# A change to a kernel

A Trainium2 kernel in Tile. Each change is traced through the code before it is run; then its result is given, and at the end why.

## The inputs

From the reference program:

~~~python
D_MODEL = 1024
BATCH = 1
SEQ = 1024
DEPTH = 1
ATT_HEADS = 8
HEAD_DIM = 64
D_ATT = ATT_HEADS * HEAD_DIM
Q_BLOCK = 128
ATT_SCALE = HEAD_DIM ** -0.5
FORGET_BIAS_MEAN = 2.0
D_CONV = 256
CONV_WIDTH = 31
POOL_WINDOWS = (2, 4, 8, 16)
N_POOL = len(POOL_WINDOWS)
POOL_GROUP = 64
D_POOL = N_POOL * POOL_GROUP
D_MIX = D_ATT + D_CONV + D_POOL
D_IN = 3 * D_ATT + ATT_HEADS + 2 * D_CONV + D_POOL
D_FF = 2816
FFN_CONV_WIDTH = 3
EPS = 1e-6
NEG = -1e30
kernel_name = 'hybrid_fox_conformer_pool_block'
_drawn_inputs = setup_inputs
def setup_inputs(seed: int = 0) -> dict:
    key = jax.random.key(seed)
    ks = jax.random.split(key, 20)
    f32 = jnp.float32
    L = DEPTH
    def nrm(k, shape, scale):
        return jax.random.normal(k, shape, f32) * scale
    return {
        'x': nrm(ks[0], (BATCH, SEQ, D_MODEL), 1.0),
        'norm1_g': 1.0 + nrm(ks[1], (L, D_MODEL), 0.02),
        'w_in': nrm(ks[2], (L, D_MODEL, D_IN), D_MODEL ** -0.5),
        'b_f': FORGET_BIAS_MEAN + nrm(ks[3], (L, ATT_HEADS), 0.5),
        'q_norm_g': 1.0 + nrm(ks[4], (L, HEAD_DIM), 0.02),
        'k_norm_g': 1.0 + nrm(ks[5], (L, HEAD_DIM), 0.02),
        'conv_dw_w': nrm(ks[6], (L, CONV_WIDTH, D_CONV), CONV_WIDTH ** -0.5),
        'conv_dw_b': nrm(ks[7], (L, D_CONV), 0.02),
        'conv_ln_g': 1.0 + nrm(ks[8], (L, D_CONV), 0.02),
        'conv_ln_b': nrm(ks[9], (L, D_CONV), 0.02),
        'conv_pw_w': nrm(ks[10], (L, D_CONV, D_CONV), D_CONV ** -0.5),
        'pool_w': nrm(ks[11], (L, N_POOL, POOL_GROUP, POOL_GROUP), POOL_GROUP ** -0.5),
        'pool_scale': 1.0 + nrm(ks[12], (L, D_POOL), 0.1),
        'w_out': nrm(ks[13], (L, D_MIX, D_MODEL), D_MIX ** -0.5),
        'norm2_g': 1.0 + nrm(ks[14], (L, D_MODEL), 0.02),
        'w_up': nrm(ks[15], (L, D_MODEL, 2 * D_FF), D_MODEL ** -0.5),
        'ffn_dw_w': nrm(ks[16], (L, FFN_CONV_WIDTH, 2 * D_FF), FFN_CONV_WIDTH ** -0.5),
        'w_down': nrm(ks[17], (L, D_FF, D_MODEL), D_FF ** -0.5),
    }
def setup_inputs(seed=0):
    import zlib
    import numpy as np
    out = dict(_drawn_inputs(seed))
    spreads = {}
    factors = {'norm1_g': 3.933,
     'q_norm_g': 8.0,
     'k_norm_g': 8.0,
     'conv_dw_b': 4.931,
     'conv_ln_g': 26.554,
     'conv_ln_b': 24.68,
     'norm2_g': 4.339}
    for name, (base, spread) in spreads.items():
        noise = np.random.default_rng([zlib.crc32(name.encode()), seed]).standard_normal(out[name].shape)
        drawn = base * np.exp(spread * noise) if base else spread * noise
        out[name] = __import__('jax').numpy.asarray(drawn.astype(out[name].dtype))
    for name, factor in factors.items():
        out[name] = (out[name] * factor).astype(out[name].dtype)
    return out
~~~

## The kernel

This version passes the check below.

~~~python
from contextlib import ExitStack
import concourse.bass as bass
import concourse.tile as tile
from concourse import mybir
from concourse.masks import make_identity
from concourse._compat import with_exitstack
F32 = mybir.dt.float32
F32R = mybir.dt.float32r
BF16 = mybir.dt.bfloat16
AF = mybir.ActivationFunctionType
ALU = mybir.AluOpType
AX = mybir.AxisListType
PSUM = bass.MemoryType.PSUM
P = 128
S = 1024
D = 1024
NT = S // P
KT = D // P
H = 8
DH = 64
D_IN = 2312
C_V, C_A, C_B, C_P = 1024, 1544, 1800, 2056
D_FF = 2816
NF = D_FF // P
CW = 31
PAD = CW - 1
EPS = 1e-6
BIG = 1e30
PC_G1, PC_CB, PC_LG, PC_LB, PC_PS = 0, 8, 10, 12, 14
PC_QG, PC_KG, PC_DW, PC_FW, PC_BF = 16, 17, 18, 80, 212
PC_N = 220
@with_exitstack
def tile_hybrid_block(ctx: ExitStack, tc: tile.TileContext, x: bass.AP, xT: bass.AP, prm: bass.AP,
                      g2: bass.AP, w_in: bass.AP, conv_pw: bass.AP, pool_w: bass.AP, w_out: bass.AP,
                      w_up: bass.AP, w_down: bass.AP, out: bass.AP):
    nc = tc.nc
    left = dict(side="left")
    right = dict(side="right")
    def split(dst_hi, dst_lo, src, lo=None):
        nc.scalar.copy(out=dst_hi, in_=src)
        (lo or nc.vector).tensor_tensor(out=dst_lo, in0=src, in1=dst_hi.bitcast(F32), op=ALU.subtract)
    def mm3(ps, a_hi, a_lo, b_hi, b_lo, first, last):
        nc.tensor.matmul(ps, a_hi, b_hi, start=first, stop=False)
        nc.tensor.matmul(ps, a_hi, b_lo, start=False, stop=False)
        nc.tensor.matmul(ps, a_lo, b_hi, start=False, stop=last)
    const = ctx.enter_context(tc.tile_pool(name="const", bufs=1, **left))
    mxa = ctx.enter_context(tc.tile_pool(name="mxa", bufs=2, **left))
    s8 = ctx.enter_context(tc.tile_pool(name="s8", bufs=6, **right))
    par = const.tile([P, PC_N], F32, name="par")
    nc.sync.dma_start(out=par, in_=prm)
    def pc(col):
        return par[:, col:col + 1]
    ident = const.tile([P, P], F32, name="ident")
    make_identity(nc, ident)
    sel = const.tile([64, H], F32R, name="sel")
    nc.vector.tensor_tensor(out=sel, in0=ident[0:64, 0:8], in1=ident[0:64, 32:40], op=ALU.add)
    ident_b = const.tile([P, P], BF16, name="ident_b")
    nc.vector.tensor_copy(out=ident_b, in_=ident)
    mask_b = const.tile([P, P], BF16, name="mask_b")
    nc.gpsimd.memset(mask_b, 0.0)
    nc.gpsimd.affine_select(out=mask_b, in_=mask_b, pattern=[[-1, P]], compare_op=ALU.is_ge, fill=BIG, base=0,
                            channel_multiplier=1)
    nhalf = const.tile([P, H], F32, name="nhalf")
    nc.vector.memset(nhalf, -0.5)
    nqg = const.tile([P, 1], F32, name="nqg")
    nc.vector.tensor_scalar(out=nqg, in0=pc(PC_QG), scalar1=-(DH ** -0.5), scalar2=None, op0=ALU.mult)
    def rsqrt(dst, ss, n, cols):
        nc.gpsimd.tensor_scalar(out=dst, in0=ss, scalar1=1.0 / n, scalar2=EPS, op0=ALU.mult, op1=ALU.add)
        nc.gpsimd.tensor_tensor(out=dst, in0=dst, in1=nhalf[:, 0:cols], op=ALU.pow)
    cum_ctx = ExitStack()
    cumx = cum_ctx.enter_context(tc.tile_pool(name="cump", bufs=1, **right)).tile([64, S], F32R, name="cumx")
    rstd = const.tile([P, NT], F32, name="rstd")
    pa = ExitStack()
    hp = pa.enter_context(tc.tile_pool(name="hp", bufs=1, **left))
    wp = pa.enter_context(tc.tile_pool(name="wp", bufs=16, **left))
    tp_ = pa.enter_context(tc.tile_pool(name="tp_", bufs=3, **left))
    pa2 = ExitStack()
    rp = pa2.enter_context(tc.tile_pool(name="rp", bufs=4, **right))
    sp = pa2.enter_context(tc.tile_pool(name="sp", bufs=2, **right))
    pmm = pa.enter_context(tc.tile_pool(name="pmm", bufs=6, space=PSUM))
    ptp = pa.enter_context(tc.tile_pool(name="ptp", bufs=2, space=PSUM))
    def raw(shape, name):
        t = rp.tile([P, 1056], F32, name=name, tag="raw")
        return t[0:shape[0], 0:shape[1]]
    def mmps():
        return pmm.tile([P, 512], F32, name="mm", tag="mm")
    def tpps():
        return ptp.tile([P, 512], F32, name="tp", tag="tp")
    hT = [[hp.tile([P, S], F32R, name=f"h{p}_{k}") for k in range(KT)] for p in "hl"]
    hhi, hlo = hT
    def load_xT(k):
        xr = raw((P, S), "xr")
        if k > 0:
            nc.sync.dma_start(out=xr, in_=xT[k * P:(k + 1) * P, :])
        for half in range(2):
            sl = slice(half * 512, half * 512 + 512)
            if k == 0:
                nc.sync.dma_start(out=xr[:, sl], in_=xT[0:P, sl])
            nc.scalar.activation(out=hhi[k][:, sl], in_=xr[:, sl], func=AF.Copy, scale=pc(PC_G1 + k))
            nc.vector.scalar_tensor_tensor(out=hlo[k][:, sl], in0=xr[:, sl], scalar=pc(PC_G1 + k),
                                           in1=hhi[k][:, sl].bitcast(F32), op0=ALU.mult, op1=ALU.subtract)
    wt = {}
    def load_w(k, c0, widths, lo=None):
        n = sum(widths)
        wr = raw((P, n), "wr")
        nc.sync.dma_start(out=wr, in_=w_in[k * P:(k + 1) * P, c0:c0 + n])
        o = 0
        for w in widths:
            t = wp.tile([P, 2, 264], F32R, name="w", tag="w")
            split(t[:, 0, 0:w], t[:, 1, 0:w], wr[:, o:o + w], lo)
            wt[(c0 + o, k)] = t
            o += w
    mcp = [mxa.tile([P, 4, 512], F32, name=f"mcp{g}", tag="mx") for g in range(2)]
    u = s8.tile([P, 2, 1056], F32, name="u", tag="s8")
    acc = s8.tile([P, 2, 1056], F32, name="acc", tag="s8")
    vv = [s8.tile([P, 2112], F32, name=f"v{i}", tag="s8")[:, 0:2048].rearrange("p (t c) -> p t c", t=NT)
          for i in range(2)]
    rb = s8.tile([P, 2112], F32, name="rb", tag="s8")[:, 0:S]
    put = s8.tile([P, 2, 1056], F32, name="pu", tag="s8")
    xst = [v.rearrange("p t c -> p (t c)")[:, a * D:(a + 1) * D] for v in vv for a in range(2)]
    pd = sp.tile([P, 2, 16], F32, name="pd", bufs=1)
    pw_hl = sp.tile([P, 2, 2, P], F32R, name="pw_hl", bufs=1)
    cw_hl = sp.tile([P, 2, 2, 256], F32R, name="cw_hl", bufs=1)
    fgt = sp.tile([P, NT, H], F32, name="fgt", bufs=1)
    nc.vector.memset(u[:, :, 0:PAD], 0.0)
    feats = [("b", 0), ("a", 0), ("b", 1), ("a", 1), ("p", 0), ("p", 1)]
    c_of = {"a": C_A, "b": C_B, "p": C_P}
    def feat_mm(ps, f, k, half):
        kind, i = f
        t = wt[(c_of[kind], k)]
        sl = slice(half * 512, half * 512 + 512)
        ws = slice(i * P, (i + 1) * P)
        mm3(ps, t[:, 0, ws], t[:, 1, ws], hhi[k][:, sl], hlo[k][:, sl], k == 0, k == KT - 1)
    def feat_evac(pss, f, half):
        kind, i = f
        sl = slice(half * 512, half * 512 + 512)
        if kind == "b":
            ub = u[:, i, PAD + half * 512:PAD + half * 512 + 512]
            nc.vector.tensor_tensor(out=ub, in0=pss, in1=rb[:, sl], op=ALU.mult)
            nc.scalar.activation(out=ub, in_=ub, func=AF.Sigmoid)
        if kind == "a":
            ua = u[:, i, PAD + half * 512:PAD + half * 512 + 512]
            ar = raw((P, 512), "ar")
            nc.vector.tensor_tensor(out=ar, in0=pss, in1=rb[:, sl], op=ALU.mult)
            nc.gpsimd.tensor_tensor(out=ua, in0=ar, in1=ua, op=ALU.mult)
        else:
            nc.vector.tensor_tensor(out=pu[i][:, 16 + half * 512:528 + half * 512], in0=pss, in1=rb[:, sl],
                                    op=ALU.mult)
    def x_stats(t):
        xt = xst[t % 4]
        nc.sync.dma_start(out=xt, in_=x[t * P:(t + 1) * P, :])
        nc.scalar.activation(out=xt, in_=xt, func=AF.Square, accum_out=ssq[:, t:t + 1])
    ones = sp.tile([P, P], F32, name="ones", bufs=1)
    nc.vector.memset(ones, 1.0)
    ssq = sp.tile([P, NT], F32, name="ssq", bufs=1)
    pu = []
    def row_bcast(half):
        ts = slice(half * 4, half * 4 + 4)
        rsqrt(rstd[:, ts], ssq[:, ts], D, 4)
        dg = acc[:, half, 0:512]
        for j in range(4):
            nc.vector.tensor_scalar(out=dg[:, j * P:(j + 1) * P], in0=ident,
                                    scalar1=rstd[:, half * 4 + j:half * 4 + j + 1], scalar2=None, op0=ALU.mult)
        ps = tpps()
        nc.tensor.matmul(ps, ones, dg, start=True, stop=True)
        nc.vector.tensor_copy(out=rb[:, half * 512:half * 512 + 512], in_=ps)
    def pool_work():
        pos = sp.tile([P, 16], F32, name="pos", bufs=1)
        nc.gpsimd.iota(pos, pattern=[[1, 16]], base=1, channel_multiplier=0,
                       allow_small_or_imprecise_dtypes=True)
        invw = sp.tile([P, 2], F32, name="invw", bufs=1)
        for g, w in enumerate((2, 4, 8, 16)):
            rows = slice((g % 2) * 64, (g % 2) * 64 + 64)
            nc.vector.tensor_scalar(out=pd[rows, g // 2, :], in0=pos[rows], scalar1=float(w), scalar2=None,
                                    op0=ALU.min)
            nc.vector.memset(invw[rows, g // 2:g // 2 + 1], 1.0 / w)
        nc.vector.reciprocal(out=pd, in_=pd)
        for i in range(2):
            cur = pu[i]
            for s in range(2 if i == 0 else 4):
                sh = 1 << s
                last = s == (1 if i == 0 else 3)
                nxt = raw((P, 1056), "pn")
                nc.vector.memset(nxt[:, 0:16], 0.0)
                rows = slice(64, P) if last else slice(0, P)
                nc.gpsimd.tensor_tensor(out=nxt[rows, 16:16 + S], in0=cur[rows, 16:16 + S],
                                        in1=cur[rows, 16 - sh:16 - sh + S], op=ALU.add)
                if last:
                    nc.vector.tensor_copy(out=nxt[0:64, 16:16 + S], in_=cur[0:64, 16:16 + S])
                cur = nxt
                yield
            ui = pu[i][:, 16:16 + S]
            m16 = sp.tile([P, 16], F32, name="m16")
            nc.vector.tensor_tensor(out=m16, in0=cur[:, 16:32], in1=pd[:, i, :], op=ALU.mult)
            nc.vector.tensor_tensor(out=m16, in0=m16, in1=ui[:, 0:16], op=ALU.subtract)
            d = raw((P, S), "d")
            nc.vector.scalar_tensor_tensor(out=d, in0=cur[:, 16:16 + S], scalar=invw[:, i:i + 1], in1=ui,
                                           op0=ALU.mult, op1=ALU.subtract)
            nc.vector.tensor_copy(out=d[:, 0:16], in_=m16)
            yield
            for half in range(2):
                dhl = sp.tile([P, 2, 512], F32R, name="dhl", tag="shl")
                split(dhl[:, 0], dhl[:, 1], d[:, half * 512:half * 512 + 512])
                ps = tpps()
                mm3(ps, pw_hl[:, 0, i, :], pw_hl[:, 1, i, :], dhl[:, 0], dhl[:, 1], True, True)
                nc.vector.tensor_scalar(out=mcp[half][:, 2 + i, :], in0=ps, scalar1=pc(PC_PS + i), scalar2=None,
                                        op0=ALU.mult)
                yield
    def taps(c):
        for half in range(2):
            o = half * 512
            a = acc[:, c, o:o + 512]
            nc.vector.tensor_scalar(out=a, in0=u[:, c, o:o + 512], scalar1=pc(PC_DW + c * CW),
                                    scalar2=pc(PC_CB + c), op0=ALU.mult, op1=ALU.add)
            yield
            for j in range(1, CW):
                nc.vector.scalar_tensor_tensor(out=a, in0=u[:, c, o + j:o + j + 512],
                                               scalar=pc(PC_DW + c * CW + j), in1=a, op0=ALU.mult, op1=ALU.add)
                yield
    def conv_tail(half):
        o = half * 512
        yt = raw((P, S), "y").rearrange("p (t c) -> p t c", t=4)
        for t in range(4):
            ps = tpps()
            for c in range(2):
                nc.tensor.transpose(out=ps[:, c * P:(c + 1) * P], in_=acc[:, c, o + t * P:o + (t + 1) * P],
                                    identity=ident)
            st = sp.tile([P, 6], F32, name="st")
            nc.vector.bn_stats(out=st, in_=ps[:, 0:256])
            mv = sp.tile([P, 2], F32, name="mv")
            nc.vector.bn_aggr(out=mv, in_=st)
            rs = sp.tile([P, 1], F32, name="rs")
            rsqrt(rs, mv[:, 1:2], 1.0, 1)
            nc.vector.tensor_scalar(out=yt[:, t, :], in0=ps[:, 0:256], scalar1=mv[:, 0:1], scalar2=rs, op0=ALU.subtract,
                                    op1=ALU.mult)
            yield
        shl = []
        for c in range(2):
            ps = tpps()
            for t in range(4):
                nc.tensor.transpose(out=ps[:, t * P:(t + 1) * P], in_=yt[:, t, c * P:(c + 1) * P], identity=ident)
            sf = raw((P, 512), "sf")
            nc.scalar.activation(out=sf, in_=ps, func=AF.Silu, scale=pc(PC_LG + c), bias=pc(PC_LB + c))
            s_ = sp.tile([P, 2, 512], F32R, name="s_", tag="shl")
            split(s_[:, 0], s_[:, 1], sf)
            shl.append(s_)
            yield
        for n in range(2):
            ps = tpps()
            for c in range(2):
                mm3(ps, cw_hl[:, 0, c, n * P:(n + 1) * P], cw_hl[:, 1, c, n * P:(n + 1) * P],
                    shl[c][:, 0], shl[c][:, 1], c == 0, c == 1)
            nc.vector.tensor_copy(out=mcp[half][:, n, :], in_=ps)
            yield
    def side_work():
        yield from taps(0)
        yield from taps(1)
        yield from conv_tail(0)
        yield from conv_tail(1)
        yield from pool_work()
    bg = side_work()
    def step(n):
        for _ in range(n):
            next(bg, None)
    early, late = feats[:2], feats[2:]
    fps = {(f, half): mmps() for f in early for half in range(2)}
    for k in range(KT):
        load_w(k, C_A, (256, 256))
        load_xT(k)
        for f in early:
            for half in range(2):
                feat_mm(fps[f, half], f, k, half)
    for t in range(NT):
        x_stats(t)
    for k in range(KT):
        load_w(k, C_P, (256,), nc.gpsimd)
    pu += [put[:, i, :] for i in range(2)]
    for i in range(2):
        nc.vector.memset(pu[i][:, 0:16], 0.0)
    for half in range(2):
        row_bcast(half)
    for f in early:
        for half in range(2):
            feat_evac(fps[f, half], f, half)
    for f in late:
        for half in range(2):
            ps = mmps()
            for k in range(KT):
                feat_mm(ps, f, k, half)
            feat_evac(ps, f, half)
            step(7)
    cwr = raw((P, 512), "cwr").rearrange("p (c n) -> p c n", c=2)
    nc.sync.dma_start(out=cwr, in_=conv_pw.rearrange("(c p) n -> p c n", p=P))
    split(cw_hl[:, 0], cw_hl[:, 1], cwr)
    pwr = raw((P, 256), "pwr").rearrange("p (c n) -> p c n", c=2)
    nc.vector.memset(pwr, 0.0)
    for g in range(4):
        ps_ = slice((g % 2) * 64, (g % 2) * 64 + 64)
        nc.sync.dma_start(out=pwr[ps_, g // 2, (g % 2) * 64:(g % 2) * 64 + 64], in_=pool_w[g])
    split(pw_hl[:, 0], pw_hl[:, 1], pwr)
    tok_chunks = [(C_V, 256), (C_V + 256, 264), (0, 256), (512, 256), (256, 256), (768, 256)]
    qk = {}
    def tok_mm(c0, w, t):
        ps = mmps()
        ts = slice(t * P, (t + 1) * P)
        for k in range(KT):
            w_ = wt[(c0, k)]
            mm3(ps[:, 0:w], hhi[k][:, ts], hlo[k][:, ts], w_[:, 0, 0:w], w_[:, 1, 0:w], k == 0, k == KT - 1)
        return ps
    def gate_cumsum():
        fz = sp.tile([P, NT * H], F32, name="fz", bufs=1)
        z = fgt.rearrange("p t h -> p (t h)")
        nc.vector.scalar_tensor_tensor(out=fz, in0=z, scalar=-1.0, in1=z, op0=ALU.mult, op1=ALU.max)
        nc.scalar.activation(out=fz, in_=fz, func=AF.Exp, scale=-1.0)
        nc.vector.tensor_scalar(out=fz, in0=fz, scalar1=1.0, scalar2=None, op0=ALU.add)
        nc.scalar.activation(out=fz, in_=fz, func=AF.Ln)
        nc.vector.scalar_tensor_tensor(out=fz, in0=z, scalar=0.0, in1=fz, op0=ALU.min, op1=ALU.subtract)
        lf = raw((H, S), "lf")
        for half in range(2):
            ps = tpps()
            for j in range(4):
                t = half * 4 + j
                nc.tensor.transpose(out=ps[0:H, j * P:(j + 1) * P], in_=fz[:, t * H:(t + 1) * H], identity=ident)
            nc.vector.tensor_copy(out=lf[:, half * 512:half * 512 + 512], in_=ps[0:H, :])
        cum = raw((H, S), "cum")
        nc.vector.tensor_tensor_scan(out=cum, data0=lf, data1=lf, initial=0.0, op0=ALU.add, op1=ALU.min)
        nc.vector.memset(cumx.bitcast(F32), 0.0)
        nc.vector.tensor_copy(out=cumx[0:H], in_=cum)
        nc.vector.tensor_tensor(out=cumx[32:32 + H], in0=cum, in1=cumx[0:H].bitcast(F32), op=ALU.subtract)
    qkT = {}
    qkp_ctx = ExitStack()
    rows = [slice(0, 64), slice(64, 128)]
    def prep_pair(pr, bank):
        ch, off = pr // 2, (pr % 2) * P
        tl = []
        for e in range(2):
            tl.append([qkp.tile([P, S], F32R, name=n, tag=n) for n in ("qT", "kh", "kl")])
            qkT[2 * pr + e] = tl[e]
        for src in range(2):
            for half in range(2):
                ps = bank()
                sl = slice(half * 512, half * 512 + 512)
                for j in range(4):
                    nc.tensor.transpose(out=ps[:, j * P:(j + 1) * P],
                                        in_=qk[src, ch][:, half * 4 + j, off:off + P], identity=ident)
                for e in range(2):
                    r, o = rows[e], rows[1 - e]
                    qT, kh, kl = tl[e]
                    hi, lo, gain = (qT, qT, nqg[r]) if src == 0 else (kh, kl, par[r, PC_KG:PC_KG + 1])
                    ro = o if src == 0 else r
                    nc.scalar.activation(out=hi[r, sl], in_=ps[r, :], func=AF.Copy, scale=gain)
                    nc.vector.scalar_tensor_tensor(out=lo[ro, sl], in0=ps[r, :], scalar=gain,
                                                   in1=hi[r, sl].bitcast(F32), op0=ALU.mult, op1=ALU.subtract)
                    if src == 1:
                        for t in (kh, kl):
                            nc.sync.dma_start(out=t[o, sl].bitcast(F32), in_=t[r, sl].bitcast(F32))
                yield
    for k in range(KT):
        load_w(k, C_V, (256, 264), nc.gpsimd)
    for ci, (c0, w) in enumerate(tok_chunks):
        if ci >= 2:
            dst = s8.tile([P, 2112], F32, name="qk", tag="s8")[:, 0:2048].rearrange("p (t c) -> p t c", t=NT)
            qk[ci % 2, (ci - 2) // 2] = dst
        if ci == 4:
            for _ in bg:
                pass
            pa2.close()
            qkp = qkp_ctx.enter_context(tc.tile_pool(name="qkp", bufs=3, **right))
            bg = prep_pair(0, tpps)
        for t in range(NT):
            ps = tok_mm(c0, w, t)
            if ci + 2 < len(tok_chunks):
                load_w(t, tok_chunks[ci + 2][0], (256,), nc.gpsimd)
            if ci < 2:
                nc.scalar.activation(out=vv[ci][:, t, :], in_=ps[:, 0:256], func=AF.Copy, scale=rstd[:, t:t + 1])
                if ci == 1:
                    nc.vector.scalar_tensor_tensor(out=fgt[:, t, :], in0=ps[:, 256:264],
                                                   scalar=rstd[:, t:t + 1],
                                                   in1=par[:, PC_BF:PC_BF + H], op0=ALU.mult, op1=ALU.add)
                step(3)
            else:
                sq = tp_.tile([P, DH], F32, name="sq")
                ss = tp_.tile([P, 4], F32, name="ss")
                for e in range(4):
                    nc.scalar.activation(out=sq, in_=ps[:, e * DH:(e + 1) * DH], func=AF.Square,
                                         scale=rstd[:, t:t + 1], accum_out=ss[:, e:e + 1])
                rsqrt(ss, ss, DH, 4)
                nc.gpsimd.tensor_scalar(out=ss, in0=ss, scalar1=rstd[:, t:t + 1], scalar2=None, op0=ALU.mult)
                nc.vector.tensor_tensor(out=dst[:, t, :].rearrange("p (h d) -> p h d", d=DH),
                                        in0=ps[:, 0:256].rearrange("p (h d) -> p h d", d=DH),
                                        in1=ss[:, :, None].broadcast_to([P, 4, DH]), op=ALU.mult)
                step(3 if ci < 4 else 1)
        if ci == 1:
            gate_cumsum()
    for _ in bg:
        pass
    pa.close()
    mxb = ctx.enter_context(tc.tile_pool(name="mxb", bufs=4, **left))
    matt = [mxb.tile([P, 4, 512], F32, name=f"matt{g}", tag="mx") for g in range(2)]
    pb = ExitStack()
    bp = pb.enter_context(tc.tile_pool(name="bp", bufs=2, **left))
    psS = pb.enter_context(tc.tile_pool(name="psS", bufs=2, space=PSUM))
    psT = pb.enter_context(tc.tile_pool(name="psT", bufs=2, space=PSUM))
    psX = pb.enter_context(tc.tile_pool(name="psX", bufs=2, space=PSUM))
    psF = pb.enter_context(tc.tile_pool(name="psF", bufs=2, space=PSUM))
    def xbank():
        return psX.tile([P, 512], F32, name="px", tag="px")
    def fbank():
        return psF.tile([P, 512], F32, name="f", tag="f")
    hd = {}
    def prep_head(h):
        vhl = bp.tile([P, NT, P], F32R, name="vhl")
        src = vv[h // 4][:, :, (h % 4) * DH:(h % 4) * DH + DH]
        split(vhl[:, :, 0:DH], vhl[:, :, DH:P], src, nc.gpsimd)
        ck = bp.tile([P, S], F32, name="ck")
        for half in range(2):
            ps = fbank()
            sl = slice(half * 512, half * 512 + 512)
            nc.tensor.matmul(ps, sel[:, h:h + 1].broadcast_to([64, P]), cumx[:, sl], start=True, stop=True)
            nc.scalar.copy(out=ck[:, sl], in_=ps)
        hd[h] = (vhl, ck)
    pr_t = {}
    def scores(h, g):
        qT, kh, kl = qkT[h]
        vhl, ck = hd[h]
        for i in (2 * g, 2 * g + 1):
            n = (i + 1) * P
            pt = bp.tile([P, S], F32, name="p", bufs=6)
            m = bp.tile([P, 2], F32, name="m", bufs=6)
            init = 3e38
            for c0 in range(0, n, 512):
                c1 = min(n, c0 + 512)
                ps = psS.tile([P, 512], F32, name="s", tag="s")
                for b, part in enumerate((kh, kl)):
                    nc.tensor.matmul(ps[:, 0:c1 - c0], qT[:, i * P:(i + 1) * P], part[:, c0:c1], start=b == 0,
                                     stop=b == 1 and c1 < n)
                if c1 == n:
                    nc.tensor.matmul(ps[:, n - P - c0:n - c0], ident_b, mask_b, start=False, stop=True)
                mc = m[:, c0 // 512:c0 // 512 + 1]
                nc.vector.tensor_tensor_reduce(out=pt[:, c0:c1], in0=ps[:, 0:c1 - c0], in1=ck[:, c0:c1], scale=1.0,
                                               scalar=init, op0=ALU.add, op1=ALU.min, accum_out=mc)
                init = mc
            l = bp.tile([P, 2], F32, name="l", bufs=6)
            nc.scalar.activation(out=pt[:, 0:n], in_=pt[:, 0:n], func=AF.Exp, scale=-1.0, bias=init,
                                 accum_out=l[:, 0:1])
            nc.vector.reciprocal(out=l[:, 1:2], in_=l[:, 0:1])
            nc.gpsimd.tensor_tensor(out=pt[:, 0:n], in0=pt[:, 0:n], in1=l[:, 1:2].broadcast_to([P, n]), op=ALU.mult)
            pr_t[h, i] = pt
    def values(h, g):
        vhl, ck = hd[h]
        p0, p1 = pr_t[h, 2 * g], pr_t[h, 2 * g + 1]
        po = xbank()
        for jj in range(g + 1):
            ps = psT.tile([P, 512], F32, name="t", tag="t")
            j0, j1 = 2 * jj, 2 * jj + 1
            srcs = [(p0, j0), (p1, j0), (p1, j1)] if jj == g else [(p0, j0), (p1, j0), (p0, j1), (p1, j1)]
            for a, (p, j) in enumerate(srcs):
                nc.tensor.transpose(out=ps[:, a * P:(a + 1) * P], in_=p[:, j * P:(j + 1) * P], identity=ident)
            n = len(srcs) * P
            pt = bp.tile([P, 2, 512], F32R, name="pt", bufs=4)
            split(pt[:, 0, 0:n], pt[:, 1, 0:n], ps[:, 0:n])
            c = 512 - n if jj == g else 0
            for b in range(2):
                if jj == 0 and b == 1:
                    pt0 = pt
                else:
                    nc.tensor.matmul(po[:, 0:256], vhl[:, j0, :], pt[:, b, 0:256], start=jj + b == 0, stop=False)
                nc.tensor.matmul(po[:, c:256], vhl[:, j1, :], pt[:, b, 256:n], start=False, stop=False)
        nc.tensor.matmul(po[:, 0:256], vhl[:, 0, :], pt0[:, 1, 0:256], start=False, stop=True)
        r = slice((h % 2) * 64, (h % 2) * 64 + 64)
        tmp = bp.tile([P, 256], F32, name="at")
        nc.scalar.copy(out=tmp[r, :], in_=po[64:128, 0:256])
        o = (g % 2) * 256
        nc.vector.tensor_tensor(out=matt[g // 2][r, h // 2, o:o + 256], in0=po[0:64, 0:256], in1=tmp[r, :], op=ALU.add)
    x2 = [None] * 4
    wo = {}
    def load_wo(half, k0):
        sl = slice(half * 512, half * 512 + 512)
        for a in range(2):
            t = s8.tile([P, 2112], F32R, name="wo", tag="s8")[:, 0:2048].rearrange("p (k a n) -> p k a n", k=2, a=2)
            for b in range(2):
                k = k0 + 2 * a + b
                wr = bp.tile([P, 512], F32, name="wor")
                nc.sync.dma_start(out=wr, in_=w_out[k * P:(k + 1) * P, sl])
                split(t[:, b, 0], t[:, b, 1], wr, nc.gpsimd)
                wo[k, half] = t[:, b]
    def x2_slice(t, half):
        return x2[t // 2][:, (t % 2) * D + half * 512:(t % 2) * D + half * 512 + 512]
    def mix_mm(ps, m, half, k0):
        for n in range(4):
            w = wo[k0 + n, half]
            mm3(ps, m[:, 0, n, :], m[:, 1, n, :], w[:, 0], w[:, 1], n == 0, n == 3)
    def mix_out(g, half):
        for t in range(4 * g, 4 * g + 4):
            m = bp.tile([P, 2, 4, P], F32R, name="ms", bufs=1)
            o = (t % 4) * P
            split(m[:, 0], m[:, 1], mcp[g][:, :, o:o + P], nc.gpsimd)
            xr = bp.tile([P, 512], F32, name="wor")
            sl = slice(half * 512, half * 512 + 512)
            nc.sync.dma_start(out=xr, in_=x[t * P:(t + 1) * P, sl])
            ps = fbank()
            mix_mm(ps, m, half, 4)
            nc.vector.tensor_tensor(out=x2_slice(t, half), in0=ps, in1=xr, op=ALU.add)
            yield
    def mix_work():
        x2[0] = mxb.tile([P, 2048], F32, name="x2", tag="mx")
        x2[1] = mxb.tile([P, 2048], F32, name="x2", tag="mx")
        load_wo(0, 4)
        yield from mix_out(0, 0)
        while not prep_done[0]:
            yield
        load_wo(1, 4)
        yield from mix_out(0, 1)
        x2[2] = mxa.tile([P, 2048], F32, name="x2", tag="mx")
        x2[3] = s8.tile([P, 2112], F32, name="x2s", tag="s8")[:, 0:2048]
        yield from mix_out(1, 0)
        load_wo(0, 0)
        yield from mix_out(1, 1)
        load_wo(1, 0)
        yield
    prep_done = [False]
    fill = mix_work()
    stages = [(h, g) for h in range(H) for g in (3, 0, 2, 1)]
    LOOK = 2
    prep_head(0)
    for st in stages[:LOOK]:
        scores(*st)
    pp = None
    for n, (h, g) in enumerate(stages):
        if n % 4 == 0 and h + 1 < H:
            prep_head(h + 1)
        if n + LOOK < len(stages):
            scores(*stages[n + LOOK])
        if n % 8 == 1 and h + 2 < H:
            pp = prep_pair(h // 2 + 1, fbank)
        if pp is not None:
            next(pp, None)
            prep_done[0] |= h == 5 and n % 8 == 7
        values(h, g)
        if n >= 4 and n % 2 == 0:
            next(fill, None)
            if prep_done[0]:
                next(fill, None)
    for _ in fill:
        pass
    pb.close()
    qkp_ctx.close()
    cum_ctx.close()
    hp2 = ctx.enter_context(tc.tile_pool(name="hp2", bufs=1, **left))
    h2 = [[hp2.tile([P, S], F32R, name=f"g{p}_{k}") for k in range(KT)] for p in "hl"]
    h2hi, h2lo = h2
    pcx = ExitStack()
    cp = pcx.enter_context(tc.tile_pool(name="cp", bufs=2, **left))
    psC = pcx.enter_context(tc.tile_pool(name="psC", bufs=4, space=PSUM))
    psD = pcx.enter_context(tc.tile_pool(name="psD", bufs=4, space=PSUM))
    g2b = cp.tile([P, D], F32, name="g2b", bufs=1)
    nc.sync.dma_start(out=g2b, in_=g2)
    for t in range(NT):
        g, o = t // 4, (t % 4) * P
        xh = cp.tile([P, D], F32, name="xh")
        m = cp.tile([P, 2, 4, P], F32R, name="ms", bufs=3)
        split(m[:, 0], m[:, 1], matt[g][:, :, o:o + P])
        for half in range(2):
            ps = psC.tile([P, 512], F32, name="c", tag="c")
            mix_mm(ps, m, half, 0)
            xs = x2_slice(t, half)
            nc.vector.tensor_tensor(out=xs, in0=ps, in1=xs, op=ALU.add)
        xs = x2[t // 2][:, (t % 2) * D:(t % 2) * D + D]
        ss = cp.tile([P, 1], F32, name="ss2")
        nc.scalar.activation(out=xh, in_=xs, func=AF.Square, accum_out=ss)
        rsqrt(ss, ss, D, 1)
        nc.vector.scalar_tensor_tensor(out=xh, in0=xs, scalar=ss, in1=g2b, op0=ALU.mult, op1=ALU.mult)
        for q in range(2):
            ps = psD.tile([P, 512], F32, name="d", tag="d")
            for j in range(4):
                nc.tensor.transpose(out=ps[:, j * P:(j + 1) * P], in_=xh[:, (q * 4 + j) * P:(q * 4 + j + 1) * P],
                                    identity=ident)
            for j in range(4):
                k = q * 4 + j
                split(h2hi[k][:, t * P:(t + 1) * P], h2lo[k][:, t * P:(t + 1) * P], ps[:, j * P:(j + 1) * P])
    pcx.close()
    ep = ctx.enter_context(tc.tile_pool(name="ep", bufs=3, **left))
    psU = ctx.enter_context(tc.tile_pool(name="psU", bufs=3, space=PSUM))
    psY = ctx.enter_context(tc.tile_pool(name="psY", bufs=2, space=PSUM))
    wu, wd, gg = {}, {}, {}
    def load_up(f):
        r = mxb.tile([P, 2, KT, P], F32, name="wur", tag="mx")
        nc.sync.dma_start(out=r[:, 0], in_=w_up[f])
        nc.sync.dma_start(out=r[:, 1], in_=w_up[NF + f])
        for e in range(2):
            t = s8.tile([P, 2112], F32R, name="wu", tag="s8")[:, 0:2048].rearrange("p (a k n) -> p a k n", a=2, k=KT)
            split(t[:, 0], t[:, 1], r[:, e])
            wu[e, f] = t
        dr = ep.tile([P, D], F32, name="wdr", bufs=2)
        nc.sync.dma_start(out=dr, in_=w_down[f * P:(f + 1) * P, :])
        t = s8.tile([P, 2112], F32R, name="wd", tag="s8")[:, 0:2048].rearrange("p (a n) -> p a n", a=2)
        split(t[:, 0], t[:, 1], dr)
        wd[f] = t
    def up(f):
        a = []
        for e in range(2):
            ps = psU.tile([P, S], F32, name="u", tag="u")
            t = wu[e, f]
            for half in range(2):
                sl = slice(half * 512, half * 512 + 512)
                for k in range(KT):
                    mm3(ps[:, sl], t[:, 0, k, :], t[:, 1, k, :], h2hi[k][:, sl], h2lo[k][:, sl], k == 0, k == KT - 1)
            w0 = PC_FW + (e * NF + f) * 3
            ac = ep.tile([P, S], F32, name="ac")
            nc.scalar.activation(out=ac, in_=ps, func=AF.Copy, scale=pc(w0 + 2))
            nc.vector.scalar_tensor_tensor(out=ac[:, 1:S], in0=ps[:, 0:S - 1], scalar=pc(w0 + 1), in1=ac[:, 1:S],
                                           op0=ALU.mult, op1=ALU.add)
            nc.vector.scalar_tensor_tensor(out=ac[:, 2:S], in0=ps[:, 0:S - 2], scalar=pc(w0), in1=ac[:, 2:S],
                                           op0=ALU.mult, op1=ALU.add)
            if e == 0:
                nc.scalar.activation(out=ac, in_=ac, func=AF.Silu)
            a.append(ac)
        nc.gpsimd.tensor_tensor(out=a[1], in0=a[1], in1=a[0], op=ALU.mult)
        gt = ep.tile([P, 2, S], F32R, name="gt")
        split(gt[:, 0], gt[:, 1], a[1])
        gg[f] = gt
    def down(fs, last):
        for t in range(NT):
            ts = slice(t * P, (t + 1) * P)
            for half in range(2):
                sl = slice(half * 512, half * 512 + 512)
                ps = psY.tile([P, 512], F32, name="y", tag="y")
                for n, f in enumerate(fs):
                    mm3(ps, gg[f][:, 0, ts], gg[f][:, 1, ts], wd[f][:, 0, sl], wd[f][:, 1, sl], n == 0,
                        n == len(fs) - 1)
                xs = x2_slice(t, half)
                with tc.high_priority():
                    nc.vector.tensor_tensor(out=xs, in0=xs, in1=ps, op=ALU.add)
                if last:
                    nc.sync.dma_start(out=out[ts, sl], in_=xs)
    load_up(0)
    for f in range(NF):
        if f + 1 < NF:
            load_up(f + 1)
        up(f)
        if f >= 2 and f % 2 == 0:
            down((f - 2, f - 1), False)
    down((NF - 2, NF - 1), True)
_INS = ["x", "xT", "prm", "g2", "w_in", "conv_pw", "pool_w", "w_out", "w_up", "w_down"]
_OUTS = [((1024, 1024), "float32")]
def _layout(i):
    import numpy as np
    def cols(a):
        return np.asarray(a).reshape(-1, P).T
    x = np.asarray(i["x"])[0]
    prm = np.concatenate([
        cols(i["norm1_g"][0]), cols(i["conv_dw_b"][0]), cols(i["conv_ln_g"][0]), cols(i["conv_ln_b"][0]),
        cols(i["pool_scale"][0]),
        cols(np.tile(np.asarray(i["q_norm_g"][0]), 2)), cols(np.tile(np.asarray(i["k_norm_g"][0]), 2)),
        np.asarray(i["conv_dw_w"][0]).reshape(CW, 2, P).transpose(2, 1, 0).reshape(P, 2 * CW),
        np.asarray(i["ffn_dw_w"][0]).reshape(3, 2 * NF, P).transpose(2, 1, 0).reshape(P, 6 * NF),
        np.tile(np.asarray(i["b_f"][0])[None], (P, 1)),
    ], axis=1)
    return {
        "x": x,
        "xT": x.T,
        "prm": prm,
        "g2": np.tile(np.asarray(i["norm2_g"][0])[None], (P, 1)),
        "w_in": np.asarray(i["w_in"])[0],
        "conv_pw": np.asarray(i["conv_pw_w"])[0],
        "pool_w": np.asarray(i["pool_w"])[0],
        "w_out": np.asarray(i["w_out"])[0],
        "w_up": np.asarray(i["w_up"])[0].reshape(KT, P, 2 * NF, P).transpose(2, 1, 0, 3),
        "w_down": np.asarray(i["w_down"])[0],
    }
def kernel(**inputs):
    import numpy as _np
    import concourse.bacc as _bacc
    import concourse.tile as _tile
    from concourse import mybir as _mybir
    from concourse.bass_utils import run_bass_kernel_spmd as _run
    laid = _layout(inputs)
    nc = _bacc.Bacc("TRN2", target_bir_lowering=False, num_devices=1)
    arrays, args = {}, []
    for name in _INS:
        a = _np.ascontiguousarray(laid[name])
        arrays[f"in_{name}_dram"] = a
        args.append(nc.dram_tensor(f"in_{name}_dram", a.shape, _mybir.dt.from_np(a.dtype), kind="ExternalInput").ap())
    for i, (shape, dtype) in enumerate(_OUTS):
        dt = _mybir.dt.from_np(_np.dtype(dtype))
        args.append(nc.dram_tensor(f"out_{i}_dram", shape, dt, kind="ExternalOutput").ap())
    with _tile.TileContext(nc, schedule_with_timeline_sim=True) as tc:
        tile_hybrid_block(tc, *args)
    r = _run(nc, [arrays], core_ids=[0])
    got = tuple(r.results[0][f"out_{i}_dram"] for i in range(len(_OUTS)))
    return got[0].reshape(1, S, D)
~~~

## The check

Each version is built for the chip and then run in the instruction-level simulator with its race detector on. The run must end, and the outputs must be finite and agree with the reference within bounds. A version can fail by a data race, a semaphore race, a deadlock, NaN or inf, wrong values, a read of memory that it has not written, or a refusal by the build. The simulator fills memory that was never written with NaN and refuses most reads of bytes that still belong to an earlier tile. Tile gives a tile its slot at its first write; tiles of one tag take their slots in the order in which the code first writes them, while other ready work may be reordered; a deadlock over slots is found when the kernel is built. The race detector takes semaphore waits and drains, with what follows from them, as order. Queue order serves between TensorE's matmuls and transposes, except in the row-tile case below; on another engine it does not order a compute instruction's write after an earlier compute instruction's read, whatever the distance. It also counts as data races, when nothing orders them, two engines on one PSUM bank and 32-partition quadrant, reads included; two matmuls from different row tiles of one tiling mode into one bank and quadrant; and two Pool instructions in which different Q7 cores both read or both write the same 16 partitions, the cores being counted from each operand's start partition. A wait on an engine's compute instruction covers its earlier compute instructions. Most reads of SBUF or PSUM bytes last written under another tensor's name are refused, padding included.

## Change 1, to the kernel above

~~~diff
--- before.py
+++ after.py
@@ -531,7 +531,7 @@
             prep_head(h + 1)
         if n + LOOK < len(stages):
             scores(*stages[n + LOOK])
-        if n % 8 == 1 and h + 2 < H:
+        if n % 8 == 3 and h + 2 < H:
             pp = prep_pair(h // 2 + 1, fbank)
         if pp is not None:
             next(pp, None)
~~~

### Trace

1. The diff has one hunk. The condition that starts `pp = prep_pair(h // 2 + 1, fbank)` moves from `n % 8 == 1` to `n % 8 == 3`. It touches when the `qkp` tiles (`qT`, `kh`, `kl`, bufs=3) are traced, the `psF` bank (`fbank`), and the order of those writes against `scores` and `prep_done`. No shape, engine or tag changes.

2. Indices. `stages` has 32 entries, with four per head in the order g = 3, 0, 2, 1, so h = n // 4. At n % 8 == 3, h is even: n = 3 (h=0, pair 1), n = 11 (h=2, pair 2), n = 19 (h=4, pair 3). At n = 27, h = 6 and `h + 2 < H` is false. The right pairs are still made.

3. Length of the generator. `prep_pair` yields once per (src, half), so four `next` calls do the work: call 1 is q half 0, call 2 is q half 1, call 3 is k half 0, call 4 is k half 1. Call 4 alone writes columns 512:1024 of `kh` and `kl`, through the activation, the `scalar_tensor_tensor`, and the `dma_start` to the other 64 rows. Before the change the calls for pair 1 fell at n = 1, 2, 3, 4. After it they fall at n = 3, 4, 5, 6.

4. Is everything written before the first `scores` of the pair? `scores(*stages[n + LOOK])` with LOOK = 2 reaches stage 8, which is (2, 3), at n = 6. In the loop body that call stands above `next(pp, None)`. So at n = 6 the code traces `scores(2, 3)` first and call 4 second. `qkT[2]` was set in call 1 at n = 3, so the lookup succeeds and Python raises no error.

5. What `scores(2, 3)` reads. With g = 3, i is 6 and then 7, so n inside is 896 and then 1024. `qT[:, i * P:(i + 1) * P]` covers columns 768:1024, written by call 2 at n = 4. For c0 = 0, `part[:, 0:512]` was written by call 3 at n = 5. For c0 = 512, `part[:, c0:c1]` is columns 512:896 and then 512:1024 of `kh` and `kl`. No instruction traced so far writes those columns of these tiles.

6. Could dependency tracking put call 4 ahead of the matmul? Dependencies follow the traced accesses: the matmul read comes first, so the later write of 512:1024 waits for that read as a write after a read. The read has no producer to wait for. Reordering ready work does not cross that dependency, so the matmul sees the slot's old bytes on every schedule.

7. Which bytes are there? Heads 0 and 1 took two of the three slots of each tag; head 2 takes the third at its first write. Its columns 0:512 are new, but 512:1024 hold whatever earlier lay at that address. `qkp` opened on the right side after `pa2.close()`, where `rp` and `sp` had been, so those bytes are either left by an earlier tile or still at the NaN fill. The first kind of read is refused because the bytes were last written under another name; the second is a read of unwritten memory. For pair 2 the same pattern recurs at n = 14, when `scores(4, 3)` precedes call 4 and the slot holds head 1's keys.

8. Other places. Is there a slot deadlock? At n = 3, head 3's tiles need head 0's slots, and all of `scores(0, ...)` was traced by n = 1. At n = 11, heads 4 and 5 need the slots of heads 1 and 2, whose last scores were traced at n = 5 and n = 9. No cycle appears. `prep_done` is set at n = 23, after pair 3's call 4 at n = 22, so `load_wo(1, 4)` does not start before the qk data are consumed. `fbank` still rotates two tiles.

9. Weighing. The slot order and `prep_done` hold. The fault in steps 4 to 7 is certain and falls at the first look-ahead into head 2: the c0 = 512 matmuls read half of `kh` one call too early. The forecast is a refused read of unwritten or foreign bytes, ahead of any NaN or wrong value in the output.

Verdict before the run: it reads memory that it has not written, or goes out of bounds (chance of passing: 3 in 100).

### Result

The version read memory that it had not written, or went out of bounds.

~~~text
RuntimeError: Attempt to read data for sbuf tensor kh_3191 (id: 368) accessed memory that's potentially conflicting with
  - pos_2071 (line 168, id: 246)
  - invw_2073 (line 171, id: 247)
  - m16_2090 (line 193, id: 250)
  - m16_2245 (line 193, 
~~~

## Trying a fix

Steps 4 to 7 found this fault: the message refuses a read of kh_3191 because its bytes may still belong to pos_2071, invw_2073 and m16_2090, tiles of the closed `sp` pool. The message is cut after m16_2245. A repair must trace all four prep calls before `scores` at n = 6.

~~~diff
--- before.py
+++ after.py
@@ -536,4 +536,5 @@
         if pp is not None:
             next(pp, None)
+            next(pp, None)
             prep_done[0] |= h == 5 and n % 8 == 7
         values(h, g)
~~~

Two calls per stage put pair 1 at n = 3 and 4, before `scores(2, 3)` at n = 6; later pairs follow alike. Moving `scores` below a single call would leave call 4 at n = 6, after `load_wo(0, 4)` at n = 4 needs the `s8` slots of `qk`, while `mix_out` takes an `fbank` tile ahead of call 3: a likely deadlock. Here call 4 precedes that fill. The remaining risk is a denser burst on the two `fbank` slots, which only wait in order. Chance of passing: 91 in 100.

The patched version passed the check.

The pass confirms the cure: pair 1 is filled by n = 4, ahead of the look-ahead, and the start stays at `n % 8 == 3`. The patched version was not run on a chip. Given up is the spread of four calls over four stages. The forecast's "a likely deadlock" is not borne out: the failing version had call 4 after that fill too, and its run ended in a refused read. Placing `scores` below `next` is untested.

## Why change 1 failed

The order in which the code traces its accesses decides: a read must be traced after the write that supplies it, because a write traced later can only wait for the read. Before the change, pair 1's last call came at n = 4, two iterations ahead of the first look-ahead into head 2, which protected these lines.

A chip would be harmed too: by the code, the scores would use stale bytes as keys (not run).

The trace in hindsight. The forecast was right. Steps 3 to 6 decided it, and they hold, as do the recounts of the calls, of pair 2 at n = 14 and of `prep_done` at n = 23. Step 7 left open whether the bytes were unwritten or an earlier tile's; the message settles that they overlap earlier tiles. Step 8's absence of a slot deadlock fits a program that was built and run as far as this read. The recurrence for pair 2 was not reached in the failing run; the patched version, with pair 2's calls at n = 11 and 12, passed.

To carry over. When a generator that fills tiles in pieces is started later, list the iteration of each piece and compare it with the first look-ahead read of that piece's bytes, including their order within an iteration.
